# Final RMS norm split over the Scalar, GpSimd and Vector engines

A Trainium2 kernel in raw Bass, reviewed for correctness before it was run.

## The reference

~~~python
import jax, jax.numpy as jnp
from jax import lax
import numpy as np
D_MODEL = 1024
BATCH = 1
SEQ = 128
DEPTH = 1
DEC_BATCH = 1
DEC_SEQ = 512
PAST_LEN = 256
GRID_W = 64
D_CONV = 512
CONV_K = 31
D_MLSTM = 512
N_HEADS = 4
HEAD_DIM = D_MLSTM // N_HEADS
CHUNK = 64
N_GROUPS = 4
EXPERTS_PER_GROUP = 4
N_EXPERTS = N_GROUPS * EXPERTS_PER_GROUP
TOP_K_IN_GROUP = 2
D_EXPERT = 256
N_ADA = 6
EPS = 1e-6
N_IN = 2 * D_CONV + 4 * D_MLSTM + 4 * N_HEADS + 2 * D_MODEL
kernel_name = 'hybrid_conv_mlstm_hmoe_diffusion_step'
def _in_splits():
    s0 = D_CONV
    s1 = 2 * D_CONV
    s2 = s1 + D_MLSTM
    s3 = s2 + D_MLSTM
    s4 = s3 + D_MLSTM
    s5 = s4 + D_MLSTM
    s6 = s5 + 4 * N_HEADS
    s7 = s6 + D_MODEL
    return [s0, s1, s2, s3, s4, s5, s6, s7]
def rms_norm(x, g):
    x32 = x.astype(jnp.float32)
    y = x32 * lax.rsqrt(jnp.mean(x32 * x32, axis=-1, keepdims=True) + EPS)
    return (y * g.astype(jnp.float32)).astype(x.dtype)
def layer_norm(x, g, b):
    x32 = x.astype(jnp.float32)
    mu = jnp.mean(x32, axis=-1, keepdims=True)
    xc = x32 - mu
    y = xc * lax.rsqrt(jnp.mean(xc * xc, axis=-1, keepdims=True) + EPS)
    return (y * g.astype(jnp.float32) + b.astype(jnp.float32)).astype(x.dtype)
def depthwise_conv(u, w, b, grid_w):
    B, T, C = u.shape
    if grid_w is not None:
        rows = T // grid_w
        u = u.reshape(B * rows, grid_w, C)
    y = lax.conv_general_dilated(
        u, w[:, None, :].astype(u.dtype), window_strides=(1,),
        padding=[(CONV_K // 2, CONV_K // 2)],
        dimension_numbers=('NWC', 'WIO', 'NWC'), feature_group_count=C)
    return (y + b.astype(y.dtype)).reshape(B, T, C)
def mlstm_dir(q, k, v, i_pre, f_pre, C0, n0, m0):
    B, H, T, Dh = q.shape
    nc = T // CHUNK
    q = q.astype(jnp.float32) * (HEAD_DIM ** -0.5)
    k = k.astype(jnp.float32)
    v = v.astype(jnp.float32)
    li = i_pre.astype(jnp.float32)
    lf = jax.nn.log_sigmoid(f_pre.astype(jnp.float32))
    def chunks(a):
        return jnp.moveaxis(a.reshape(a.shape[:2] + (nc, CHUNK) + a.shape[3:]), 2, 0)
    causal = jnp.tril(jnp.ones((CHUNK, CHUNK), dtype=bool))
    def step(carry, xs):
        C, n, m = carry
        qc, kc, vc, ic, lfc = xs
        bcum = jnp.cumsum(lfc, axis=-1)
        dmat = bcum[..., :, None] - bcum[..., None, :] + ic[..., None, :]
        dmat = jnp.where(causal, dmat, -jnp.inf)
        m_inter = bcum + m[..., None]
        m_t = jnp.maximum(m_inter, jnp.max(dmat, axis=-1))
        w_intra = jnp.exp(dmat - m_t[..., None])
        w_inter = jnp.exp(m_inter - m_t)
        s = jnp.einsum('bhtd,bhsd->bhts', qc, kc) * w_intra
        num = jnp.einsum('bhts,bhsd->bhtd', s, vc) + w_inter[..., None] * jnp.einsum('bhtd,bhde->bhte', qc, C)
        den = jnp.sum(s, axis=-1) + w_inter * jnp.einsum('bhtd,bhd->bht', qc, n)
        h = num / jnp.maximum(jnp.abs(den), jnp.exp(-m_t))[..., None]
        b_last = bcum[..., -1]
        g = b_last[..., None] - bcum + ic
        m_new = jnp.maximum(b_last + m, jnp.max(g, axis=-1))
        wk = jnp.exp(g - m_new[..., None])
        decay = jnp.exp(b_last + m - m_new)
        C_new = decay[..., None, None] * C + jnp.einsum('bhs,bhsd,bhse->bhde', wk, kc, vc)
        n_new = decay[..., None] * n + jnp.einsum('bhs,bhsd->bhd', wk, kc)
        return (C_new, n_new, m_new), h
    init = (C0.astype(jnp.float32), n0.astype(jnp.float32), m0.astype(jnp.float32))
    (C, n, m), h = lax.scan(step, init, (chunks(q), chunks(k), chunks(v), chunks(li), chunks(lf)))
    h = jnp.moveaxis(h, 0, 2).reshape(B, H, T, Dh)
    return h, (C, n, m)
def bi_mlstm(q, k, v, ig, fg, C0, n0, m0):
    hf, (Cf, nf, mf) = mlstm_dir(q, k, v, ig[:, 0], fg[:, 0], C0[:, 0], n0[:, 0], m0[:, 0])
    flip = lambda a: jnp.flip(a, axis=2)
    hb, (Cb, nb, mb) = mlstm_dir(flip(q), flip(k), flip(v), flip(ig[:, 1]), flip(fg[:, 1]),
                                 C0[:, 1], n0[:, 1], m0[:, 1])
    h = hf + flip(hb)
    return h, (jnp.stack([Cf, Cb], axis=1), jnp.stack([nf, nb], axis=1), jnp.stack([mf, mb], axis=1))
def hier_moe(h, p):
    B, T, D = h.shape
    x = h.reshape(B * T, D)
    gl = (x @ p['w_rg']).astype(jnp.float32) + p['b_rg'].astype(jnp.float32)
    gp = jax.nn.softmax(gl, axis=-1)
    gp_sel, gsel = lax.top_k(gp, 1)
    el = (x @ p['w_re']).astype(jnp.float32) + p['b_re'].astype(jnp.float32)
    el = el.reshape(-1, N_GROUPS, EXPERTS_PER_GROUP)
    el_sel = jnp.take_along_axis(el, gsel[:, :, None], axis=1)[:, 0]
    ep = jax.nn.softmax(el_sel, axis=-1)
    topv, topi = lax.top_k(ep, TOP_K_IN_GROUP)
    topv = topv / jnp.sum(topv, axis=-1, keepdims=True)
    weights = gp_sel * topv
    idx = gsel * EXPERTS_PER_GROUP + topi
    combine = jnp.einsum('nk,nke->ne', weights, jax.nn.one_hot(idx, N_EXPERTS, dtype=jnp.float32))
    combine = combine.astype(h.dtype)
    g = jnp.einsum('nd,edf->nef', x, p['w_e_gate'])
    u = jnp.einsum('nd,edf->nef', x, p['w_e_up'])
    act = jax.nn.silu(g) * u * combine[:, :, None]
    out = jnp.einsum('nef,efd->nd', act, p['w_e_down'])
    return out.reshape(B, T, D)
def trunk_layer(x, mod, C0, n0, m0, grid_w, p):
    B, T, _ = x.shape
    shift1, scale1, gate1, shift2, scale2, gate2 = (mod[:, i, None, :] for i in range(N_ADA))
    h = rms_norm(x, p['norm1_g']) * (1 + scale1) + shift1
    z = h @ p['w_in'] + p['b_in']
    a, ga, q, k, v, o, g_if, g_ma, g_mb = jnp.split(z, _in_splits(), axis=-1)
    u = a * jax.nn.sigmoid(ga)
    u = depthwise_conv(u, p['w_dw'], p['b_dw'], grid_w)
    u = jax.nn.silu(layer_norm(u, p['conv_ln_g'], p['conv_ln_b']))
    br_a = u @ p['w_conv_out']
    to_heads = lambda t: t.reshape(B, T, N_HEADS, HEAD_DIM).transpose(0, 2, 1, 3)
    g_if = (g_if.reshape(B, T, 2, 2, N_HEADS) + p['b_gates']).transpose(0, 2, 3, 4, 1)
    hm, st = bi_mlstm(to_heads(q), to_heads(k), to_heads(v), g_if[:, :, 0], g_if[:, :, 1], C0, n0, m0)
    hm = hm * lax.rsqrt(jnp.mean(hm * hm, axis=-1, keepdims=True) + EPS)
    hm = hm.transpose(0, 2, 1, 3).reshape(B, T, D_MLSTM) * p['mlstm_hn_g'].astype(jnp.float32)
    hm = (jax.nn.sigmoid(o.astype(jnp.float32)) * hm).astype(x.dtype)
    br_b = hm @ p['w_mlstm_out']
    mixed = (jax.nn.sigmoid(g_ma) * br_a + jax.nn.sigmoid(g_mb) * br_b) @ p['w_o']
    x = x + gate1 * mixed
    h2 = rms_norm(x, p['norm2_g']) * (1 + scale2) + shift2
    x = x + gate2 * hier_moe(h2, p)
    return x, st
def setup_inputs(seed: int = 0) -> dict:
    key = jax.random.key(seed)
    ks = jax.random.split(key, 32)
    nrm = lambda k, shape, s: jax.random.normal(k, shape, jnp.float32) * s
    D = D_MODEL
    f_bias = jnp.linspace(3.0, 6.0, N_HEADS, dtype=jnp.float32)
    gate_sel = jnp.array([0.0, 1.0], jnp.float32)[None, None, :, None]
    b_gates = nrm(ks[12], (DEPTH, 2, 2, N_HEADS), 0.1) + gate_sel * f_bias
    return {
        'x_prompt': nrm(ks[0], (BATCH, SEQ, D), 1.0),
        'x_sample': nrm(ks[1], (DEC_BATCH, DEC_SEQ, D), 1.0),
        'state_C': nrm(ks[2], (DEC_BATCH, DEPTH, 2, N_HEADS, HEAD_DIM, HEAD_DIM), 0.3),
        'state_n': nrm(ks[3], (DEC_BATCH, DEPTH, 2, N_HEADS, HEAD_DIM), 0.3),
        'state_m': nrm(ks[4], (DEC_BATCH, DEPTH, 2, N_HEADS), 0.5),
        'c': nrm(ks[5], (DEC_BATCH, D), 1.0),
        'c_ctx': nrm(ks[6], (D,), 1.0),
        'norm1_g': 1.0 + nrm(ks[7], (DEPTH, D), 0.05),
        'w_ada': nrm(ks[8], (DEPTH, D, N_ADA * D), 0.5 * D ** -0.5),
        'b_ada': nrm(ks[9], (DEPTH, N_ADA * D), 0.02),
        'w_in': nrm(ks[10], (DEPTH, D, N_IN), D ** -0.5),
        'b_in': nrm(ks[11], (DEPTH, N_IN), 0.02),
        'b_gates': b_gates,
        'w_dw': nrm(ks[13], (DEPTH, CONV_K, D_CONV), CONV_K ** -0.5),
        'b_dw': nrm(ks[14], (DEPTH, D_CONV), 0.02),
        'conv_ln_g': 1.0 + nrm(ks[15], (DEPTH, D_CONV), 0.05),
        'conv_ln_b': nrm(ks[16], (DEPTH, D_CONV), 0.02),
        'w_conv_out': nrm(ks[17], (DEPTH, D_CONV, D), D_CONV ** -0.5),
        'mlstm_hn_g': 1.0 + nrm(ks[18], (DEPTH, D_MLSTM), 0.05),
        'w_mlstm_out': nrm(ks[19], (DEPTH, D_MLSTM, D), D_MLSTM ** -0.5),
        'w_o': nrm(ks[20], (DEPTH, D, D), D ** -0.5),
        'norm2_g': 1.0 + nrm(ks[21], (DEPTH, D), 0.05),
        'w_rg': nrm(ks[22], (DEPTH, D, N_GROUPS), D ** -0.5),
        'b_rg': nrm(ks[23], (DEPTH, N_GROUPS), 0.01),
        'w_re': nrm(ks[24], (DEPTH, D, N_EXPERTS), D ** -0.5),
        'b_re': nrm(ks[25], (DEPTH, N_EXPERTS), 0.01),
        'w_e_gate': nrm(ks[26], (DEPTH, N_EXPERTS, D, D_EXPERT), D ** -0.5),
        'w_e_up': nrm(ks[27], (DEPTH, N_EXPERTS, D, D_EXPERT), D ** -0.5),
        'w_e_down': nrm(ks[28], (DEPTH, N_EXPERTS, D_EXPERT, D), D_EXPERT ** -0.5),
        'norm_final_g': 1.0 + nrm(ks[29], (D,), 0.05),
    }
def reference(x_prompt, x_sample, state_C, state_n, state_m, c, c_ctx, norm1_g, w_ada, b_ada,
              w_in, b_in, b_gates, w_dw, b_dw, conv_ln_g, conv_ln_b, w_conv_out, mlstm_hn_g,
              w_mlstm_out, w_o, norm2_g, w_rg, b_rg, w_re, b_re, w_e_gate, w_e_up, w_e_down,
              norm_final_g):
    B = x_prompt.shape[0]
    zC = jnp.zeros((B, 2, N_HEADS, HEAD_DIM, HEAD_DIM), jnp.float32)
    zn = jnp.zeros((B, 2, N_HEADS, HEAD_DIM), jnp.float32)
    zm = jnp.zeros((B, 2, N_HEADS), jnp.float32)
    xp, xs = x_prompt, x_sample
    new_C, new_n, new_m = [], [], []
    for l in range(DEPTH):
        p = {
            'norm1_g': norm1_g[l], 'w_in': w_in[l], 'b_in': b_in[l], 'b_gates': b_gates[l],
            'w_dw': w_dw[l], 'b_dw': b_dw[l], 'conv_ln_g': conv_ln_g[l], 'conv_ln_b': conv_ln_b[l],
            'w_conv_out': w_conv_out[l], 'mlstm_hn_g': mlstm_hn_g[l], 'w_mlstm_out': w_mlstm_out[l],
            'w_o': w_o[l], 'norm2_g': norm2_g[l], 'w_rg': w_rg[l], 'b_rg': b_rg[l], 'w_re': w_re[l],
            'b_re': b_re[l], 'w_e_gate': w_e_gate[l], 'w_e_up': w_e_up[l], 'w_e_down': w_e_down[l],
        }
        mod_ctx = (jax.nn.silu(c_ctx)[None, :] @ w_ada[l] + b_ada[l]).reshape(1, N_ADA, D_MODEL)
        mod_lat = (jax.nn.silu(c) @ w_ada[l] + b_ada[l]).reshape(-1, N_ADA, D_MODEL)
        xp, (Cl, nl, ml) = trunk_layer(xp, mod_ctx, zC, zn, zm, None, p)
        new_C.append(Cl)
        new_n.append(nl)
        new_m.append(ml)
        xs, _ = trunk_layer(xs, mod_lat, state_C[:, l], state_n[:, l], state_m[:, l], GRID_W, p)
    new_state_C = jnp.stack(new_C, axis=1)
    new_state_n = jnp.stack(new_n, axis=1)
    new_state_m = jnp.stack(new_m, axis=1)
    y_prompt = rms_norm(xp, norm_final_g)
    y_sample = rms_norm(xs, norm_final_g)
    return (y_prompt, y_sample, new_state_C, new_state_n, new_state_m)
_drawn_inputs = setup_inputs
def setup_inputs(seed=0):
    import zlib
    import numpy as np
    out = dict(_drawn_inputs(seed))
    spreads = {}
    factors = {'state_C': 8.0,
     'state_n': 8.0,
     'state_m': 8.0,
     'b_dw': 8.0,
     'conv_ln_g': 6.649,
     'conv_ln_b': 7.014,
     'mlstm_hn_g': 8.0,
     'norm2_g': 2.88,
     'b_rg': 8.0,
     'b_re': 7.197}
    for name, (base, spread) in spreads.items():
        noise = np.random.default_rng([zlib.crc32(name.encode()), seed]).standard_normal(out[name].shape)
        drawn = base * np.exp(spread * noise) if base else spread * noise
        out[name] = __import__('jax').numpy.asarray(drawn.astype(out[name].dtype))
    for name, factor in factors.items():
        out[name] = (out[name] * factor).astype(out[name].dtype)
    return out
~~~

## The kernel before

This version passed the check below.

Parts that the change does not touch are left out, as marked.

~~~python
from contextlib import ExitStack
import concourse.bass as bass
from concourse import mybir
P = 128
D = 1024
KT = D // P
TP, TL = 128, 512
T = TP + TL
NT = T // P
HALF = T // 2
H, HD = 4, 128
DI = H * HD
CT = DI // P
CK = 31
PADW = CK // 2
GW = 64
ROWS = TL // GW
PITCH = GW + PADW
U0 = PADW
U1 = PADW + TP + PADW
UW = U1 + ROWS * PITCH
YW = UW - 2 * PADW
NE, GE, NG = 16, 4, 4
DE = 256
CAP = P
OVER = 9
HEAD = 10
PSUM_TAPS = (CK, CK, CK, CK - HEAD)
NB = NE + OVER
NS = NB + NB % 2
FILL = (NS - NE) // 2
EMPTY = 16
LOOP_AT = 13
POOL_LOOP_AT = 11
SP_LOOP_AT = 15
THREE_UNTIL = POOL_LOOP_AT
FEWER = 2
CH = 2048
RING = 4
NGRP, GRP = 4, 32
NRAW_ADA = 8
EPS = 1e-6
QS = HD ** -0.5
NEG = -1e30
F32, F32R, BF16, I32 = mybir.dt.float32, mybir.dt.float32r, mybir.dt.bfloat16, mybir.dt.int32
ALU = mybir.AluOpType
ACT = mybir.ActivationFunctionType
AX = mybir.AxisListType.X
MUL, ADD, SUB, MAX, MIN = ALU.mult, ALU.add, ALU.subtract, ALU.max, ALU.min
V_CTX, V_C, V_G1, V_BSH, V_BSC, V_BA, V_BGA, V_BQ, V_BK, V_BV, V_BO, V_BMA, V_BMB, V_BDW, V_LG, V_LB, V_HN, NV = (
    0, 8, 16, 24, 32, 40, 44, 48, 52, 56, 60, 64, 72, 80, 84, 88, 92, 96)
C_A, C_GA, C_Q, C_K, C_V, C_O, C_IF = 0, 512, 1024, 1536, 2048, 2560, 3072
C_MA, C_MB = C_IF + 16, C_IF + 16 + D
# ... lines 54 to 77 left out
UNITS = units()
G0 = len(UNITS)
WCOL = {"a": C_A, "ga": C_GA, "q": C_Q, "k": C_K, "v": C_V, "o": C_O, "gma": C_MA, "gmb": C_MB}
ZKINDS = tuple(WCOL)
# ... lines 82 to 94 left out
INPUT_AT = {0: (0,), 1: (1, 2), 2: (3, 4)}
SPLIT_H = {3: 0, 4: 1, 6: 2, 7: 3}
FIRST = (NRAW_ADA, NRAW_ADA + 1)
TILES, TILES_OF = psum_tiles()
TILE_AT = {m: n for n, m in enumerate(TILES)}
UNIT_AT = {m: n for n, m in enumerate(UNITS)}
def halved(g):
    return sum(kind != "ada" for kind, _ in UNITS[:g + 1])
LOW_BY_DVE = tuple(UNIT_AT["gma", i] + 2 for i in range(4))
LOW_PARTS = 4
EARLY_LOW = (NRAW_ADA, NRAW_ADA + 1)
LOAD_ORDER = (0, 1, 2, 3, 4, 8, 5, 6, 7) + tuple(range(9, G0))
# ... lines 107 to 110 left out
LATE_LOW = tuple(g for g in range(UNIT_AT["o", 0] + 1, G0) if UNITS[g][0] != "ada")
def chunk_order(first):
    return [0, 1, 2, 3, 4] if first == 0 else [0, 4, 3, 2, 1]
def build(nc, a, out):
    top = ExitStack()
    block_stack = ExitStack()
    def sem(name):
        return top.enter_context(nc.semaphore(name))
    def keep(name, shape, dt=F32):
        return top.enter_context(nc.sbuf_tensor(name, shape, dt))
    mod_d = nc.dram_tensor("mod_d", [2 * NGRP, 4 * D], F32, kind="Internal").ap()
    h2_d = nc.dram_tensor("h2_d", [T, D], F32, kind="Internal").ap()
    mod2_d = nc.dram_tensor("mod2_d", [2, 4 * D], F32, kind="Internal").ap()
    y_d = nc.dram_tensor("y_d", [NS * CAP, D], F32, kind="Internal").ap()
# ... lines 125 to 138 left out
    m0 = keep("m0", [64, 1])
    rms = keep("rms", [P, 32])
    bqs = keep("bqs", [P, CT])
    lgs = keep("lgs", [P, CT])
    K = 1024
    spans = []
    def place(name, at, shape, dt=F32):
        with ExitStack() as s:
            if at:
                s.enter_context(nc.sbuf_tensor(f"gap_{name}", [P, int(at)], mybir.dt.uint8))
            t = s.enter_context(nc.sbuf_tensor(name, shape, dt))
# ... lines 150 to 257 left out
    bg2 = place("bg2", R0 + 5 * K, [P, 2, D])
    gfb = place("gfb", R0 + 13 * K, [P, D])
    ya = place("ya", 20 * K, [P, NT, D])
    yo = place("yo", 60 * K, [P, NT, D])
    fsq = place("fsq", 84 * K, [P, D])
    hsqr = place("hsqr", 76 * K, [P, D])
    plane = lambda n, w: r1[:, n, 0:NT * w].rearrange("p (t w) -> p t w", w=w)
    rexp = [plane(0, NG), plane(1, 1)]
    psum = top.enter_context(nc.psum_tensor("psum", [P, 8, 512], F32))
# ... lines 267 to 287 left out
    gate_in, wg_hi, wg_lo = sem("gate_in"), sem("wg_hi"), sem("wg_lo")
    tiny_done, mods_in = sem("tiny_done"), sem("mods_in")
    mod_st = sem("mod_st")
    h_hi, h_lo = sem("h_hi"), sem("h_lo")
    h_mod = sem("h_mod")
    u_done = sem("u_done")
    turn_done, turn_free = sem("turn_done"), sem("turn_free")
    gsum_done = sem("gsum_done")
    gate_abs, gate_ln, gate_max = sem("gate_abs"), sem("gate_ln"), sem("gate_max")
    gate_rows, gate_pe, gate_tables = sem("gate_rows"), sem("gate_pe"), sem("gate_tables")
    r_done = sem("r_done")
    st_done, st_free = sem("st_done"), sem("st_free")
    w_done = sem("w_done")
    p_done = sem("p_done")
    mm_done = sem("mm_done")
    t_done = sem("t_done")
    num_done = sem("num_done")
    cout_st, m_st = sem("cout_st"), sem("m_st")
    hn_inv, hn_rstd, hn_scaled, hn_pe, hmt_done = (
        sem(n) for n in ("hn_inv", "hn_rstd", "hn_scaled", "hn_pe", "hmt_done"))
    o_done = sem("o_done")
    conv_step, ln_pe, ln_cent, ln_sq, ln_inv, ln_rstd, ln_norm, ln_y = (
        sem(n) for n in ("conv_step", "ln_pe", "ln_cent", "ln_sq", "ln_inv", "ln_rstd", "ln_norm", "ln_y"))
    sga_done = sem("sga_done")
    b_hi, b_lo = sem("b_hi"), sem("b_lo")
    ab_done, ab_free = sem("ab_done"), sem("ab_free")
    m_sum, m_hi, m_lo = sem("m_sum"), sem("m_hi"), sem("m_lo")
    mrow_in, mrow_done, mod2_st = sem("mrow_in"), sem("mrow_done"), sem("mod2_st")
    mod_in, gate2_in = sem("mod_in"), sem("gate2_in")
    lgt_pe, lgt_done = sem("lgt_pe"), sem("lgt_done")
    x2_in, x2_done = sem("x2_in"), sem("x2_done")
    wo_done, wo_free = sem("wo_done"), sem("wo_free")
    h2_ss, h2_inv, h2_rstd, h2_dve, h2_pe, h2_ev, lg_done = (
        sem(n) for n in ("h2_ss", "h2_inv", "h2_rstd", "h2_dve", "h2_pe", "h2_ev", "lg_done"))
    h2_st = sem("h2_st")
    rt_x, rt_exp, rt_pe = sem("rt_x"), sem("rt_exp"), sem("rt_pe")
    picked, hots, slots, tables = sem("picked"), sem("hots"), sem("slots"), sem("tables")
    e_hi, e_lo, d_hi, d_lo, e_used = (sem(n) for n in ("e_hi", "e_lo", "d_hi", "d_lo", "e_used"))
    slot_set = sem("slot_set")
    xg_in = [sem(f"xg_in{i}") for i in range(2)]
    xt_done, x_hi, x_lo = sem("xt_done"), sem("x_hi"), sem("x_lo")
    gu_done, sil_done, act_done, at_done, a_hi, a_lo = (
        sem(n) for n in ("gu_done", "sil_done", "act_done", "at_done", "a_hi", "a_lo"))
    y_act, y_dve = sem("y_act"), sem("y_dve")
    y_st = [sem(f"y_st{i}") for i in range(2)]
    yg_in = [sem(f"yg_in{i}") for i in range(NT)]
    f_gated, f_sum, f_ss, f_inv, f_rstd, f_out = (
        sem(n) for n in ("f_gated", "f_sum", "f_ss", "f_inv", "f_rstd", "f_out"))
    f_st = sem("f_st")
    VROWS = [(V_CTX, a["c_ctx"]), (V_C, a["c"][0]), (V_G1, a["norm1_g"][0]),
             (V_BSH, a["b_ada"][0, 0:2 * D]), (V_BA, a["b_in"][0, C_A:C_Q]), (V_BQ, a["b_in"][0, C_Q:C_IF]),
             (V_BMA, a["b_in"][0, C_MA:C_MB + D]), (V_BDW, a["b_dw"][0]), (V_LG, a["conv_ln_g"][0]),
             (V_LB, a["conv_ln_b"][0]), (V_HN, a["mlstm_hn_g"][0])]
    def wsrc(kind, i):
        if kind == "ada":
            return a["w_ada"][0, :, i * 256:(i + 1) * 256].rearrange("(k p) n -> p k n", p=P)
        if kind in WCOL:
            c = WCOL[kind] + i * 256
            return a["w_in"][0, :, c:c + 256].rearrange("(k p) n -> p k n", p=P)
        if kind in ("wc", "wm"):
            w = a["w_conv_out" if kind == "wc" else "w_mlstm_out"]
            return w[0, :, i * 512:(i + 1) * 512].rearrange("(k p) n -> p k n", p=P)
        return a["w_o"][0, :, i * 256:(i + 1) * 256].rearrange("(k p) n -> p k n", p=P)
    def chunk(t, slot, rows):
        return t[:, slot, :].rearrange("p (k n) -> p k n", k=rows)
    def lat(plane, width):
        return conv[:, plane, width:width + ROWS * PITCH].rearrange("p (r w) -> p r w", w=PITCH)[:, :, 0:GW]
    def ab_bank(n):
        return 2 * ((len(TILES) + n) % 2)
    def head_psum(h):
        at = (6, 4)[h % 2] * 512
        return flat[:, at:at + T]
    def accp(c):
        return (4, 5, 0, 1)[c]
    CHAINS = [(h, d) for h in range(H) for d in range(2)]
    hooks = {}
    def raw_landed(eng, g):
        if RING <= g < NRAW_ADA:
            eng.wait_ge(more_in[g % RING], 16)
        else:
            eng.wait_ge(raw_in[g % RING], 16 * loads_of_slot(g))
    VEC_IN = 16 * (len(VROWS) - 1)
    GATE_IN = 16 * 8 + 32
    def chunk_used(eng, g):
        kind, i = UNITS[g]
        if TILES_OF[g]:
            eng.wait_ge(z_done, TILES_OF[g][-1][0] + 1)
        elif kind in ("wc", "wm"):
            eng.wait_ge(ab_done, 8 * (i + 1))
        else:
            eng.wait_ge(wo_done, NT * (i // 2 + 1))
    def with_high(pe, dst, terms):
        for k, (lh, ll, rh) in enumerate(terms):
            pe.matmul(dst, lh, rh, start=(k == 0), stop=False)
# ... lines 382 to 389 left out
    def h2_out(act, t):
        if t >= 2:
            act.wait_ge(lgt_pe, t - 1)
        for q in range(2):
            act.wait_ge(h2_pe, 2 * t + q + 1)
            act.activation(h2t[:, t % 2, 4 * q:4 * q + 4, :],
                           psum[:, 5 + q, :].rearrange("p (k n) -> p k n", k=4), ACT.Copy).then_inc(h2_ev, 1)
    def logits_out(act, t):
        act.wait_ge(lgt_pe, t + 1)
        act.activation(lgt[:, t, :], psum[:, 4, 0:P], ACT.Copy).then_inc(lgt_done, 1)
    def routing(dve, then):
        rf = r1[:, :, :].rearrange("p a b -> p (a b)")
# ... lines 402 to 428 left out
        W = NT * NE
# ... lines 430 to 526 left out
            pool.indirect_dma_start(out=xg[:, s, :], out_offset=None, in_=h2_d,
                                    in_offset=bass.IndirectOffsetOnAxis(ap=index, axis=0),
                                    bounds_check=T - 1, oob_is_err=False).then_inc(xg_in[s], 16)
        def known_gather(b):
            if b >= 2:
                pool.wait_ge(xt_done, 2 * b - 2)
            gather(b % 2, slot_i[:, b:b + 1])
        def counted_gather(s, b):
            pool.wait_ge(xt_done, 2 * b - 2)
            carry(1, slot_i[:, 0:1])
            pool.tensor_copy(slot_b[:, s:s + 1], slot_i[:, bass.ds(b, 1)]).then_inc(slot_set, 1)
            pool.wait_ge(slot_set, b - (POOL_LOOP_AT + 2))
            carry(0, slot_b[:, s:s + 1])
            gather(s, slot_b[:, s:s + 1])
        def low(s, b):
            pool.wait_ge(d_hi, b + 1)
            n = buffer(b, s)
            pool.tensor_tensor(down_l[n][:, :], down_raw[n][:, :], down_h[:, s, :].bitcast(F32), SUB).then_inc(d_lo, 1)
        for b in range(3):
            known_gather(b)
        for b in range(POOL_LOOP_AT):
            known_gather(b + 3)
            low(b % 2, b)
        pairs = pair_count(pool)
        with pool.Fori(POOL_LOOP_AT // 2, pairs - 2) as p:
            for b, s, _ in pair_slots(p):
                counted_gather(1 - s, b + 3)
                low(s, b)
        counted_gather(0, 2 * pairs)
        low(1, 2 * pairs - 3)
        low(0, 2 * pairs - 2)
        low(1, 2 * pairs - 1)
        pool.wait_ge(y_st[0], 16 * (pairs + 1 + FILL))
        pool.wait_ge(y_st[1], 16 * (pairs + FILL))
        carry(2, row_i[:, 0, 0:1])
        def rows_of(t, i):
            if i:
                pool.wait_ge(yg_in[t], 16)
            pool.indirect_dma_start(out=ya[:, t, :], out_offset=None, in_=y_d,
                                    in_offset=bass.IndirectOffsetOnAxis(ap=row_i[:, t, i:i + 1], axis=0),
                                    bounds_check=NS * CAP - 1, compute_op=ADD if i else ALU.bypass).then_inc(yg_in[t], 16)
        for t in range(NT + 1):
            if t < NT:
                rows_of(t, 0)
            if t:
                rows_of(t - 1, 1)
    block = top.enter_context(nc.Block())
    @block.sync
    def _(sp):
        def gate_inputs():
            sp.wait_ge(consts, 6)
            for d in range(2):
                for f in range(2):
                    rows = slice(32 * d, 32 * d + H)
                    c = C_IF + 8 * d + 4 * f
                    sp.dma_start(gbias[rows, 2 * f:2 * f + 1], a["b_in"][0, c:c + H].rearrange("(h o) -> h o", o=1)).then_inc(gate_in, 16)
                    sp.dma_start(gbias[rows, 2 * f + 1:2 * f + 2], a["b_gates"][0, d, f].rearrange("(h o) -> h o", o=1)).then_inc(gate_in, 16)
                sp.dma_start(m0[rows, :], a["state_m"][0, 0, d].rearrange("(h o) -> h o", o=1)).then_inc(gate_in, 16)
        for t in range(NT):
            src = a["x_prompt"][0] if t == 0 else a["x_sample"][0, (t - 1) * P:t * P, :]
            sp.dma_start(x5[:, t, :], src).then_inc(x_in[t], 16)
        for g in LOAD_ORDER:
            kind, i = UNITS[g]
            src = wsrc(kind, i)
            if RING <= g < NRAW_ADA:
                sp.dma_start(chunk(w_more, g % RING, src.shape[1]), src).then_inc(more_in[g % RING], 16)
                continue
            if g >= NRAW_ADA:
                chunk_used(sp, g - (NRAW_ADA if g < NRAW_ADA + RING else RING))
            sp.dma_start(chunk(w_raw, g % RING, src.shape[1]), src).then_inc(raw_in[g % RING], 16)
            if g == NRAW_ADA + RING - 1:
                gate_inputs()
            n = g - 2 * NRAW_ADA
            if 0 <= n < NS - NE:
                sp.dma_start(y_d[(NE + n) * CAP:(NE + n + 1) * CAP, :],
                             a["x_sample"][0, (n % (NT - 1)) * P:(n % (NT - 1) + 1) * P, :]).then_inc(y_st[n % 2], 16)
            if g >= NRAW_ADA + RING and UNITS[g - RING][0] == "ada":
                ada = UNITS[g - RING][1]
                sp.wait_ge(z_free, TILE_AT["ada", ada] + 1)
                for v in range(2):
                    sp.dma_start(mod_d[NGRP * v:NGRP * (v + 1), (ada - 8) * 256:(ada - 7) * 256],
                                 modrow[v:P:GRP, :]).then_inc(mod_st, 16)
        def gate_up(b, s, pick):
            n = buffer(b, s)
            for c, name in enumerate(("w_e_gate", "w_e_up")):
                if isinstance(b, int) and b < 3:
                    if n == 2:
                        sp.wait_ge(wo_done, 2 * NT)
                    else:
                        chunk_used(sp, G0 - RING + 2 * n + c)
                else:
                    sp.wait_ge(gu_done, b - 2 if isinstance(b, int) and b <= THREE_UNTIL + 1 else b - 1)
                dst, landed = (third_raw[:, c, :], more_in[c]) if n == 2 else (w_raw[:, 2 * n + c, :], raw_in[2 * n + c])
# ... lines 620 to 659 left out
        for t in range(NT):
            sp.wait_ge(f_out, t + 1)
            dst = out["y_prompt"][0] if t == 0 else out["y_sample"][0, (t - 1) * P:t * P, :]
            sp.dma_start(dst, yo[:, t, :]).then_inc(f_st, 16)
        sp.wait_ge(f_st, 16 * NT)
    @block.gpsimd
# ... lines 666 to 702 left out
    def _(pe):
# ... lines 704 to 877 left out
        STEP_AT = (2, 3, 5, 6)
# ... lines 879 to 1085 left out
    def _(act):
        def raw_hi(g):
            raw_landed(act, g)
            if g < NRAW_ADA + RING:
                chunk_used(act, g - RING)
            act.activation(w_h[:, g % RING, :], w_raw[:, g % RING, :], ACT.Copy).then_inc(hi_done, 1)
        pair = lambda tile, rows=slice(0, P): psum[rows, bank_of(tile):bank_of(tile) + 2, 0:HALF]
        halves = lambda ap: ap.rearrange("p (q n) -> p q n", q=2)
# ... lines 1094 to 1102 left out
        for t in range(NT):
            act.wait_ge(x_in[t], 16)
            act.activation(junk[:, t, :], x5[:, t, :], ACT.Square, accum_out=rms[:, t:t + 1]).then_inc(x_ss, 1)
        act.wait_ge(cols_done, 1)
        act.wait_ge(x_inv, 1)
        act.activation(rms[:, 8:8 + NT], rms[:, 8:8 + NT], ACT.Sqrt).then_inc(x_rstd, 1)
        def gate_weights():
            act.wait_ge(consts, 6)
            act.wait_ge(gw_in, 16)
            for d in range(2):
                for f in range(2):
                    act.activation(wgh[:, :, 64 * f + 32 * d:64 * f + 32 * d + H],
                                   wgr[:, :, 8 * d + 4 * f:8 * d + 4 * f + H], ACT.Copy).then_inc(wg_hi, 1)
        def input_turned(t):
            for q in range(2):
                n = 2 * t + q
                act.wait_ge(xt_turned, n + 1)
                act.activation(xt[:, 4 * q:4 * q + 4, t * P:(t + 1) * P],
                               psum[:, 2 + n % 2, :].rearrange("p (k n) -> p k n", k=4), ACT.Copy).then_inc(xt_free, 1)
        def load_state(ci):
            h, d = CHAINS[ci]
# ... lines 1124 to 1127 left out
        def turned(kind, h):
# ... lines 1129 to 1131 left out
            dst = vtok[:, h, :, 0:HD] if kind == "v" else ktok[:, h, :, :]
            act.activation(dst, src, ACT.Copy).then_inc(turn_free, 1)
        def gates():
            act.wait_ge(gate_abs, 1)
            act.activation(gz[0:64, 2, :], gz[0:64, 2, :], ACT.Exp, scale=-1.0).then_inc(act_step, 1)
            act.wait_ge(act_step, 1)
            act.activation(gz[0:64, 2, :], gz[0:64, 2, :], ACT.Ln, bias=1.0).then_inc(gate_ln, 1)
        def gates2():
# ... lines 1140 to 1143 left out
            act.activation(gz[64:128, 4, :], gz[0:64, 1, :], ACT.Exp)
            act.activation(gz[0:64, 3, :], gz[0:64, 3, :], ACT.Exp, scale=-1.0).then_inc(gate_rows, 1)
        def state_out(ci):
            h, d = CHAINS[ci]
# ... lines 1148 to 1151 left out
        def high_part(g, part):
            cols = slice(part * (CH // 2), (part + 1) * (CH // 2))
            raw_landed(act, g)
            act.activation(w_h[:, g % RING, cols], w_raw[:, g % RING, cols],
                           ACT.Copy).then_inc(hi_done if part else hi_part, 1)
        def state_share(ci, i):
            h, d = CHAINS[ci]
            n, c, col = NT * ci + i, chunk_order(d)[i], 4 * d + h
            act.wait_ge(mm_done, n + 1)
            act.wait_ge(num_done, n)
            act.activation(inter[:, :], psum[:, 7, 0:HD + 1], ACT.Copy,
                           scale=tokg[:, 1, c, col:col + 1]).then_inc(t_done, 1)
        def chain(ci):
            h, d = CHAINS[ci]
# ... lines 1166 to 1178 left out
            if d == 0:
                act.wait_ge(st_done, h + 1)
                if h:
                    act.wait_ge(p_done, 2 * NT * h)
                act.activation(st[:, :], flat[:, 6 * 512:6 * 512 + T], ACT.Copy).then_inc(st_free, 1)
            for i in range(NT - 1):
                if i:
# ... lines 1186 to 1198 left out
        def evacuate(tile, kind, i):
# ... lines 1200 to 1212 left out
            if (kind, i) == ("gmb", 7):
                act.wait_ge(ln_y, CT)
                act.wait_ge(o_done, H)
                for c in range(CT):
                    act.wait_ge(h_free, c + 1)
                    act.activation(hh[:, c, 0:TP], conv[:, accp(c), 0:TP], ACT.Copy)
                    act.activation(hh[:, c, TP:T].rearrange("p (r w) -> p r w", w=GW), lat(accp(c), U1 - U0), ACT.Copy).then_inc(b_hi, 1)
                for h in range(H):
                    if CT + h < KT - 1:
                        act.wait_ge(h_free, CT + h + 1)
                    else:
                        act.wait_ge(z_done, tile + 1)
                    act.activation(hh[:, CT + h, :], hmt[:, h, :], ACT.Copy).then_inc(b_hi, 1)
            act.wait_ge(z_done, tile + 1)
            bias = lambda base: vcol[:, base + i:base + i + 1]
            def z(dst, func, base, **more):
                act.activation(halves(dst), pair(tile), func, bias=bias(base), **more).then_inc(z_free, 1)
            if kind == "ada":
# ... lines 1231 to 1234 left out
                src = psum[:, tile % 2 if tile < NRAW_ADA else bank_of(tile), 0:256]
                act.activation(modrow[:, :], src, ACT.Copy).then_inc(z_free, 1)
            elif kind == "ga":
                if i >= 2:
# ... lines 1239 to 1242 left out
            elif kind == "gate":
# ... lines 1244 to 1246 left out
                act.activation(halves(gz[0:64, 1, :]), pair(tile, slice(64, P)), ACT.Identity,
                               bias=gsum[:, 1:2]).then_inc(z_free, 1)
                act.activation(vtok[:, :, :, HD], ones[:, 0:H * NT].rearrange("p (h t) -> p h t", h=H), ACT.Copy)
            elif kind == "v":
                if i >= 2:
# ... lines 1252 to 1260 left out
            elif kind == "q":
                act.wait_ge(u_done, CT)
                act.activation(halves(qt[:, i, :]), pair(tile), ACT.Identity, bias=bqs[:, i:i + 1],
                               scale=QS).then_inc(z_free, 1)
                if i == 0:
                    turned("k", H - 1)
# ... lines 1267 to 1269 left out
            elif kind == "o":
# ... lines 1271 to 1273 left out
                for h in ((), (0, 1), (2, 3), ())[i]:
                    act.wait_ge(hn_pe, h + 1)
                    act.activation(hmt[:, h, :], head_psum(h), ACT.Copy,
                                   scale=vcol[:, V_HN + h:V_HN + h + 1]).then_inc(hmt_done, 1)
                if i == 3:
                    act.activation(sga[:, :, :], sga[:, :, :], ACT.Sigmoid).then_inc(sga_done, 1)
            elif kind == "gmb":
# ... lines 1281 to 1288 left out
                if i == 3:
                    act.wait_ge(ln_inv, 1)
                    act.activation(lnr[:, :], lnr[:, :], ACT.Sqrt).then_inc(ln_rstd, 1)
                    for c in range(CT):
                        act.wait_ge(ln_norm, c + 1)
                        act.activation(conv[:, accp(c), 0:YW], conv[:, accp(c), 0:YW], ACT.Silu,
                                       bias=vcol[:, V_LB + c:V_LB + c + 1], scale=vcol[:, V_LG + c:V_LG + c + 1]).then_inc(ln_y, 1)
        for g, (kind, i) in enumerate(UNITS):
            if NRAW_ADA + 2 <= g + 2 < G0 and kind != "wm" and UNITS[g + 2][0] != "ada" and g + 2 not in LOW_BY_DVE:
# ... lines 1298 to 1302 left out
            if g < NRAW_ADA:
                act.wait_ge(tiny_done, g + 1)
                act.activation(mods[:, g, :], psum[:, g % 2, 256:260], ACT.Copy).then_inc(mods_in, 1)
            if g == NRAW_ADA - 3:
                raw_hi(EARLY_LOW[0])
            if g in SPLIT_H:
                for k in range(2 * SPLIT_H[g], 2 * SPLIT_H[g] + 2):
                    act.wait_ge(h_mod, k + 1)
                    act.activation(hh[:, k, :], xt[:, k, :], ACT.Copy).then_inc(h_hi, 1)
            if g == NRAW_ADA - 1:
                raw_hi(EARLY_LOW[1])
# ... lines 1314 to 1328 left out
            if kind == "wc":
                for m in range(4 * i, 4 * i + 4):
                    act.wait_ge(m_sum, m + 1)
                    act.activation(mh[:, m, :], mrg[:, m % 2, 0, :], ACT.Copy).then_inc(m_hi, 1)
                if i == 1:
                    act.wait_ge(ab_done, 16)
# ... lines 1335 to 1337 left out
        def w_hi(s, b, u, c):
            n = buffer(b, s)
            landed = 16 * loads(b, s, u)
            if c == 2:
                act.wait_ge(down_in[n], landed + 16 * (n == 2))
                act.activation(down_h[:, s, :], down_raw[n][:, :], ACT.Copy).then_inc(d_hi, 1)
            else:
                if n == 2:
                    act.wait_ge(more_in[c], landed + 16)
                else:
                    act.wait_ge(raw_in[2 * n + c], landed + 16 * loads_of_slot(G0 + 2 * n + c) - 16)
                act.activation(w_h[:, 2 * s + c, :], raw_of(b, s, c), ACT.Copy).then_inc(e_hi, 1)
        for t in range(NT):
            act.wait_ge(x2_done, t + 1)
            act.activation(hsqr[:, :], x2[:, t, :], ACT.Square, accum_out=rms[:, 16 + t:17 + t]).then_inc(h2_ss, 1)
            act.wait_ge(h2_inv, t + 1)
            act.activation(rms[:, 24 + t:25 + t], rms[:, 24 + t:25 + t], ACT.Sqrt).then_inc(h2_rstd, 1)
            if t >= 2:
                h2_out(act, t - 2)
# ... lines 1357 to 1363 left out
        load_mod(act, 3, bg2, gate2_in)
        act.dma_start(gfb[:, :], a["norm_final_g"].rearrange("(o n) -> o n", o=1).to_broadcast([P, D])).then_inc(gate2_in, 16)
        for c in range(2):
            w_hi(0, 0, 0, c)
# ... lines 1368 to 1371 left out
        def x_high(s, b, q, first=False):
# ... lines 1373 to 1375 left out
            act.activation(xh[:, s, 4 * q:4 * q + 4, :], psum[:, 2 + q, :].rearrange("p (k n) -> p k n", k=4),
                           ACT.Copy).then_inc(x_hi, 1)
        def a_high(b, first=False):
            act.wait_ge(at_done, b + 1)
            if not first:
                act.wait_ge(e_used, b)
            act.activation(ah[:, :, :], psum[:, 4, 0:DE].rearrange("p (j n) -> p j n", j=2), ACT.Copy).then_inc(a_hi, 1)
        def y_left(s, j, b, first=False):
            act.wait_ge(e_used, b + 1)
            if not first:
                act.wait_ge(y_st[s], 16 * (j + FILL))
            act.activation(yy[:, s, 0:512], psum[:, 5, :], ACT.Copy).then_inc(y_act, 1)
        def store_y(s, b):
            act.wait_ge(y_act, b + 1)
            act.wait_ge(y_dve, b + 1)
            rows = slice(b * CAP, (b + 1) * CAP) if isinstance(b, int) else bass.ds(b * CAP, CAP)
            act.dma_start(y_d[rows, :], yy[:, s, :]).then_inc(y_st[s], 16)
        for q in range(2):
            x_high(0, 0, q, True)
        def slot(b, s, u, last=False):
            early = b if isinstance(b, int) else 2
            if early > 0:
                a_high(b - 1, early == 1)
            if not last:
                for q in range(2):
                    x_high(1 - s, b + 1, q, early == 0)
            if early >= 2:
                store_y(s, b - 2)
            if not last:
                for c in range(2):
                    w_hi(1 - s, b + 1, u + s, c)
            act.wait_ge(gu_done, b + 1)
            if early > 0:
                act.wait_ge(act_done, b)
            act.activation(sil[:, :], psum[:, s, 0:DE], ACT.Silu).then_inc(sil_done, 1)
            w_hi(s, b, u, 2)
            if early > 0:
                y_left(1 - s, u - 1 + s, b - 1, early == 1)
        for b in range(LOOP_AT):
            slot(b, b % 2, b // 2)
        pairs = pair_count(act)
        with act.Fori(LOOP_AT // 2, pairs - 1) as p:
            for one in pair_slots(p):
                slot(*one)
        slot(*pair_slots(pairs - 1)[0])
        slot(*pair_slots(pairs - 1)[1], last=True)
        a_high(2 * pairs)
        store_y(1, 2 * pairs - 1)
        y_left(0, pairs, 2 * pairs)
        store_y(0, 2 * pairs)
        for t in range(NT):
            act.wait_ge(f_sum, t + 1)
            act.activation(fsq[:, :], yo[:, t, :], ACT.Square, accum_out=rms[:, t:t + 1]).then_inc(f_ss, 1)
            act.wait_ge(f_inv, t + 1)
            act.activation(rms[:, 8 + t:9 + t], rms[:, 8 + t:9 + t], ACT.Sqrt).then_inc(f_rstd, 1)
        act.wait_ge(cout_st, 32 * len(CHAINS))
        act.wait_ge(m_st, 32)
    @block.vector
    def _(dve):
        steps = [0]
        def then(ins):
            steps[0] += 1
            ins.then_inc(dve_step, 1)
            dve.wait_ge(dve_step, steps[0])
        dve.memset(cs[:, :, :], 0.0).then_inc(zeroed, 1)
        dve.wait_ge(consts, 2)
        dve.tensor_reduce(pick[:, :], ident[:, :].rearrange("p (j v) -> p v j", j=NGRP), AX, ADD).then_inc(pick_done, 1)
        dve.wait_ge(pe_start, 2)
        dve.tensor_copy(vcol[:, :], psum[:, 6, 128:128 + NV])
        dve.tensor_copy(taps[:, :], psum[:, 6, 256:256 + CK * CT]).then_inc(cols_done, 1)
        dve.wait_ge(cols_done, 1)
        dve.tensor_scalar(bqs[:, :], vcol[:, V_BQ:V_BQ + CT], QS, None, MUL)
        dve.wait_ge(x_ss, NT)
        then(dve.tensor_scalar(rms[:, 8:8 + NT], rms[:, 0:NT], 1.0 / D, EPS, MUL, ADD))
        dve.reciprocal(rms[:, 8:8 + NT], rms[:, 8:8 + NT]).then_inc(x_inv, 1)
        dve.wait_ge(x_rstd, 1)
        for t in range(NT):
            dve.tensor_scalar(x5[:, t, :], x5[:, t, :], rms[:, 8 + t:9 + t], None, MUL).then_inc(x_scaled, 1)
        def early_low(n):
            g = EARLY_LOW[n]
            dve.wait_ge(hi_done, halved(g))
            dve.tensor_tensor(w_l[:, g % RING, :], w_raw[:, g % RING, :], w_h[:, g % RING, :].bitcast(F32),
                              SUB).then_inc(lo_early, 1)
        dve.wait_ge(xt_free, 2 * NT)
        for i in range(KT // 2):
            if i == 3:
                early_low(0)
            ks = slice(2 * i, 2 * i + 2)
            dve.wait_ge(mods_in, 2 * i + 2)
            vec = lambda base: vcol[:, base + 2 * i:base + 2 * i + 2].unsqueeze(2).to_broadcast([P, 2, 2])
            two = lambda n: mods[:, n, :].rearrange("p (k v) -> p k v", k=2)
            dve.tensor_tensor(sh1[:, ks, :], two(2 * i), vec(V_BSH), ADD)
            then(dve.tensor_tensor(sc1[:, ks, :], two(2 * i + 1), vec(V_BSC), ADD))
            then(dve.scalar_tensor_tensor(out=sc1[:, ks, :], in0=sc1[:, ks, :], scalar=1.0, in1=vec(V_G1),
                                          op0=ADD, op1=MUL))
            for k in range(2 * i, 2 * i + 2):
                for v, cols in ((0, slice(0, TP)), (1, slice(TP, T))):
                    ins = dve.tensor_scalar(xt[:, k, cols], xt[:, k, cols], sc1[:, k, v:v + 1], sh1[:, k, v:v + 1], MUL, ADD)
                ins.then_inc(h_mod, 1)
            for k in range(2 * i, 2 * i + 2):
                dve.wait_ge(h_hi, k + 1)
                dve.tensor_tensor(hl[:, k, :], xt[:, k, :], hh[:, k, :].bitcast(F32), SUB).then_inc(h_lo, 1)
# ... lines 1478 to 1569 left out
        NSTEP = NT * len(CHAINS)
        TAPS_IN = [0]
# ... lines 1572 to 1689 left out
        LOW_AFTER_MERGE = {0: ("wc", 1), 1: ("wm", 1), 5: ("wo", 0), 6: ("wo", 1)}
# ... lines 1691 to 1731 left out
        for t in range(NT):
            add_mixed(NT + t)
            v = min(t, 1)
            dve.wait_ge(h2_ss, t + 1)
            then(dve.tensor_scalar(rms[:, 24 + t:25 + t], rms[:, 16 + t:17 + t], 1.0 / D, EPS, MUL, ADD))
            dve.reciprocal(rms[:, 24 + t:25 + t], rms[:, 24 + t:25 + t]).then_inc(h2_inv, 1)
            dve.wait_ge(h2_rstd, t + 1)
            then(dve.scalar_tensor_tensor(out=h2[:, t, :], in0=x2[:, t, :], scalar=rms[:, 24 + t:25 + t],
                                          in1=bsc[:, v, :], op0=MUL, op1=MUL))
            dve.tensor_tensor(h2[:, t, :], h2[:, t, :], bsh[:, v, :], ADD).then_inc(h2_dve, 1)
# ... lines 1742 to 1769 left out
        def slot(b, s, u, last=False):
            early = b if isinstance(b, int) else 2
            if early > 0:
                a_low(b - 1)
            if not last:
                for q in range(2):
                    x_low(1 - s, b + 1, q)
                w_lo(1 - s, b + 1, 0)
            dve.wait_ge(sil_done, b + 1)
            if early > 0:
                dve.wait_ge(at_done, b)
            weight = wslot[:, b:b + 1] if isinstance(b, int) else wslot[:, bass.ds(b, 1)]
            dve.scalar_tensor_tensor(out=act_[:, :], in0=psum[:, s, DE:2 * DE], scalar=weight, in1=sil[:, :],
                                     op0=MUL, op1=MUL).then_inc(act_done, 1)
            if not last:
                w_lo(1 - s, b + 1, 1)
            if early > 0:
                y_right(1 - s, u - 1 + s, b - 1, early == 1)
        for b in range(LOOP_AT):
            slot(b, b % 2, b // 2)
        pairs = pair_count(dve)
        with dve.Fori(LOOP_AT // 2, pairs - 1) as p:
            for one in pair_slots(p):
                slot(*one)
        slot(*pair_slots(pairs - 1)[0])
        slot(*pair_slots(pairs - 1)[1], last=True)
        a_low(2 * pairs)
        dve.wait_ge(d_hi, 2 * pairs + 1)
        dve.tensor_tensor(down_l[0][:, :], down_raw[0][:, :], down_h[:, 0, :].bitcast(F32), SUB).then_inc(d_lo, 1)
        y_right(0, pairs, 2 * pairs)
        dve.wait_ge(gate2_in, 48)
        def last_norm(t):
            dve.wait_ge(f_rstd, t + 1)
            dve.scalar_tensor_tensor(out=yo[:, t, :], in0=yo[:, t, :], scalar=rms[:, 8 + t:9 + t], in1=gfb[:, :],
                                     op0=MUL, op1=MUL).then_inc(f_out, 1)
        for t in range(NT + 1):
            if t < NT:
                dve.wait_ge(yg_in[t], 32)
                dve.tensor_tensor(yo[:, t, :], ya[:, t, :], bg2[:, min(t, 1), :], MUL).then_inc(f_gated, 1)
            if t:
                dve.wait_ge(f_ss, t)
                then(dve.tensor_scalar(rms[:, 7 + t:8 + t], rms[:, t - 1:t], 1.0 / D, EPS, MUL, ADD))
                dve.reciprocal(rms[:, 7 + t:8 + t], rms[:, 7 + t:8 + t]).then_inc(f_inv, 1)
            if t < NT:
                dve.wait_ge(f_gated, t + 1)
                dve.tensor_tensor(yo[:, t, :], yo[:, t, :], x2[:, t, :], ADD).then_inc(f_sum, 1)
            if t:
                last_norm(t - 1)
    top.close()
_INS = ["x_prompt", "x_sample", "state_C", "state_n", "state_m", "c", "c_ctx", "norm1_g", "w_ada", "b_ada", "w_in", "b_in",
        "b_gates", "w_dw", "b_dw", "conv_ln_g", "conv_ln_b", "w_conv_out", "mlstm_hn_g", "w_mlstm_out", "w_o", "norm2_g",
        "w_rg", "b_rg", "w_re", "b_re", "w_e_gate", "w_e_up", "w_e_down", "norm_final_g"]
_OUTS = [("y_prompt", (1, TP, D)), ("y_sample", (1, TL, D)), ("new_C", (1, 1, 2, H, HD, HD)), ("new_n", (1, 1, 2, H, HD)),
         ("new_m", (1, 1, 2, H))]
def kernel(**inputs):
    import numpy as np
    import concourse.bacc as bacc
    from concourse.bass_utils import run_bass_kernel_spmd
    nc = bacc.Bacc("TRN2", target_bir_lowering=False, num_devices=1)
    arrays, a, out = {}, {}, {}
    for name in _INS:
        x = np.ascontiguousarray(inputs[name])
        arrays[f"in_{name}"] = x
        a[name] = nc.dram_tensor(f"in_{name}", x.shape, mybir.dt.from_np(x.dtype), kind="ExternalInput").ap()
    for name, shape in _OUTS:
        out[name] = nc.dram_tensor(f"out_{name}", shape, F32, kind="ExternalOutput").ap()
    build(nc, a, out)
    r = run_bass_kernel_spmd(nc, [arrays], core_ids=[0])
    return tuple(r.results[0][f"out_{name}"] for name, _ in _OUTS)
~~~

## The change

The closing normalisation used to end with one Vector-engine pass per token tile that multiplied by both the reciprocal RMS and the final gain. For the first four tiles the change moves that pass off the Vector engine: the Scalar engine multiplies `yo` by its per-row `rstd` and signals a new semaphore `f_scaled`, and GpSimd, free once its last gathers are issued, multiplies by `gfb` and signals `f_out`. The last tile keeps the single fused Vector instruction, so the tail stays short.

~~~diff
--- before.py
+++ after.py
@@ -330,10 +330,10 @@
         sem(n) for n in ("gu_done", "sil_done", "act_done", "at_done", "a_hi", "a_lo"))
     y_act, y_dve = sem("y_act"), sem("y_dve")
     y_st = [sem(f"y_st{i}") for i in range(2)]
     yg_in = [sem(f"yg_in{i}") for i in range(NT)]
-    f_gated, f_sum, f_ss, f_inv, f_rstd, f_out = (
-        sem(n) for n in ("f_gated", "f_sum", "f_ss", "f_inv", "f_rstd", "f_out"))
+    f_scaled, f_gated, f_sum, f_ss, f_inv, f_rstd, f_out = (
+        sem(n) for n in ("f_scaled", "f_gated", "f_sum", "f_ss", "f_inv", "f_rstd", "f_out"))
     f_st = sem("f_st")
     VROWS = [(V_CTX, a["c_ctx"]), (V_C, a["c"][0]), (V_G1, a["norm1_g"][0]),
              (V_BSH, a["b_ada"][0, 0:2 * D]), (V_BA, a["b_in"][0, C_A:C_Q]), (V_BQ, a["b_in"][0, C_Q:C_IF]),
              (V_BMA, a["b_in"][0, C_MA:C_MB + D]), (V_BDW, a["b_dw"][0]), (V_LG, a["conv_ln_g"][0]),
@@ -569,8 +569,11 @@
             if t < NT:
                 rows_of(t, 0)
             if t:
                 rows_of(t - 1, 1)
+        for t in range(NT - 1):
+            pool.wait_ge(f_scaled, t + 1)
+            pool.tensor_tensor(yo[:, t, :], yo[:, t, :], gfb[:, :], MUL).then_inc(f_out, 1)
     block = top.enter_context(nc.Block())
     @block.sync
     def _(sp):
         def gate_inputs():
@@ -1427,8 +1430,11 @@
             act.wait_ge(f_sum, t + 1)
             act.activation(fsq[:, :], yo[:, t, :], ACT.Square, accum_out=rms[:, t:t + 1]).then_inc(f_ss, 1)
             act.wait_ge(f_inv, t + 1)
             act.activation(rms[:, 8 + t:9 + t], rms[:, 8 + t:9 + t], ACT.Sqrt).then_inc(f_rstd, 1)
+            if t < NT - 1:
+                act.wait_ge(f_rstd, t + 1)
+                act.activation(yo[:, t, :], yo[:, t, :], ACT.Copy, scale=rms[:, 8 + t:9 + t]).then_inc(f_scaled, 1)
         act.wait_ge(cout_st, 32 * len(CHAINS))
         act.wait_ge(m_st, 32)
     @block.vector
     def _(dve):
@@ -1812,9 +1818,9 @@
                 dve.reciprocal(rms[:, 7 + t:8 + t], rms[:, 7 + t:8 + t]).then_inc(f_inv, 1)
             if t < NT:
                 dve.wait_ge(f_gated, t + 1)
                 dve.tensor_tensor(yo[:, t, :], yo[:, t, :], x2[:, t, :], ADD).then_inc(f_sum, 1)
-            if t:
+            if t == NT:
                 last_norm(t - 1)
     top.close()
 _INS = ["x_prompt", "x_sample", "state_C", "state_n", "state_m", "c", "c_ctx", "norm1_g", "w_ada", "b_ada", "w_in", "b_in",
         "b_gates", "w_dw", "b_dw", "conv_ln_g", "conv_ln_b", "w_conv_out", "mlstm_hn_g", "w_mlstm_out", "w_o", "norm2_g",
~~~

## The check

The check is the build for the chip, then a run in the instruction-level simulator with its race detector on. The run must end, and the outputs must be finite and agree with the reference within bounds. The ways it can end:

A. it passes
B. a data race: two accesses to the same memory (SBUF, PSUM or DRAM) that nothing orders, a PSUM bank conflict among them
C. a semaphore race: a wait that different increments can meet, or an increment or clear that is not ordered with a wait and can change what the wait sees
D. deadlock or hang: instructions wait on each other for ever, whether the build finds the cycle, the simulator stops, or the run times out
E. NaN or inf turns up in an output or on the way
F. wrong values: finite, but they differ from the reference by more than the check allows
G. a read of memory that was never written or still holds another tile's data, or an access out of bounds
H. the build refuses the kernel: no space, an operand or instruction that the hardware rules do not allow, or a check of the builder such as low-precision accumulation
I. the chip stops the program with an error

## The review, before the run

**`f_out`: the place that deserves the least trust.** Before the change all five increments came from one engine, in tile order, so `sp.wait_ge(f_out, t + 1)` meant that tiles 0 to t were finished. Now four come from GpSimd (`pool.tensor_tensor(yo[:, t, :], yo[:, t, :], gfb[:, :], MUL).then_inc(f_out, 1)`). The fifth comes from DVE through `last_norm(4)`, under `if t == NT`. The total is still 5, so the last wait is met.

The question is whether the DVE increment is ordered after the fourth GpSimd one.
- `last_norm(4)` waits on `f_rstd >= 5`.
- ACT raises that after `f_sum >= 5`, its Square, and `f_inv >= 5`.
- ACT has by then issued the scale of tile 3, but in its closing loop it never waits on GpSimd. DVE does not either.
- No path leads from GpSimd's multiply of tile 3 to the DVE increment.

So `f_out >= 4` can be met by three GpSimd increments plus the DVE one. SP would then send `yo[:, 3, :]` while GpSimd is reading or rewriting it. With no ordering at all, even the lower thresholds are ambiguous.

The timing is close. The Trainium skill's GPSIMD Engine Reference measures a two-input fp32 add of 2048 elements at about 4.5 µs, which is roughly 2.2 µs for 1024 here. GpSimd enters its loop only after issuing the last gather, so four tiles take about 9 µs. The competing chain is one gather, two DVE adds or multiplies, a Square, small statistics and the final DVE pass. That is around 7 µs, so the DVE increment can land between GpSimd's third and fourth.

The older `d_lo` also has a DVE increment after GpSimd's. There DVE has already passed the last slot's `y_right`, which must follow PE's use of the preceding down weights. `f_out` has no such link.

**Checked and found safe**
- `yo` from DVE to ACT: `act.wait_ge(f_sum, t + 1)` covers the Square. The in-place scale follows the Square through `f_ss`, DVE and `f_inv`.
- `rms[:, 8+t]` on ACT: the Sqrt result is guarded by the new `act.wait_ge(f_rstd, t + 1)`, so the same-engine read is ordered.
- `yo` from ACT to GpSimd: `f_scaled` has one producer, four increments and waits 1 to 4.
- `gfb` on GpSimd: DVE passed `dve.wait_ge(gate2_in, 48)` before `f_sum`, which precedes `f_scaled`. The load is therefore ordered transitively.
- Overlap of memory: `yo` spans 60K to 80K, `fsq` starts at 84K, and `ya` ends at 40K.
- Deadlock: GpSimd issues every gather before its first `f_scaled` wait. ACT's added wait is on its own Sqrt. Of ACT's signals the DVE loop depends on `f_ss` and `f_rstd` only, so no cycle appears.
- Legality: GpSimd touches only SBUF. `ACT.Copy` with a pointer scale is already used in `state_share`. One more semaphore fits.
- Numerics: `(yo * rstd) * g` in fp32 is the same product as before.

The same missing edge could instead be reported as a data race on `yo[:, 3, :]`. However, the ambiguous wait is upstream of that DMA read, and a wait that different increments can meet is itself what a race detector on semaphores looks for.

A 4, B 17, C 74, D 1, E 0.5, F 2, G 0.5, H 1, I 0.

Forecast: C

## The result

The version failed with a semaphore race.

~~~text
SemaphoreRace: DVE (I-8666) increments semaphore 253:f_out from 4 to 5 and is not ordered after SP (I-449)'s wait for it >= 1, which can be met by Pool (I-735) (incremented it to 1) and also by this update: on hardware the wait may pass after either.
~~~

## The repair

A later version passed the same check. Against the failing version:

~~~diff
--- before.py
+++ after.py
@@ -325,20 +325,20 @@
     e_hi, e_lo, d_hi, d_lo, e_used = (sem(n) for n in ("e_hi", "e_lo", "d_hi", "d_lo", "e_used"))
     slot_set = sem("slot_set")
     xg_in = [sem(f"xg_in{i}") for i in range(2)]
     xt_done, x_hi, x_lo = sem("xt_done"), sem("x_hi"), sem("x_lo")
     gu_done, sil_done, act_done, at_done, a_hi, a_lo = (
         sem(n) for n in ("gu_done", "sil_done", "act_done", "at_done", "a_hi", "a_lo"))
     y_act, y_dve = sem("y_act"), sem("y_dve")
     y_st = [sem(f"y_st{i}") for i in range(2)]
     yg_in = [sem(f"yg_in{i}") for i in range(NT)]
-    f_scaled, f_gated, f_sum, f_ss, f_inv, f_rstd, f_out = (
-        sem(n) for n in ("f_scaled", "f_gated", "f_sum", "f_ss", "f_inv", "f_rstd", "f_out"))
+    f_scaled, f_last, f_gated, f_sum, f_ss, f_inv, f_rstd, f_out = (
+        sem(n) for n in ("f_scaled", "f_last", "f_gated", "f_sum", "f_ss", "f_inv", "f_rstd", "f_out"))
     f_st = sem("f_st")
     VROWS = [(V_CTX, a["c_ctx"]), (V_C, a["c"][0]), (V_G1, a["norm1_g"][0]),
              (V_BSH, a["b_ada"][0, 0:2 * D]), (V_BA, a["b_in"][0, C_A:C_Q]), (V_BQ, a["b_in"][0, C_Q:C_IF]),
              (V_BMA, a["b_in"][0, C_MA:C_MB + D]), (V_BDW, a["b_dw"][0]), (V_LG, a["conv_ln_g"][0]),
              (V_LB, a["conv_ln_b"][0]), (V_HN, a["mlstm_hn_g"][0])]
     def wsrc(kind, i):
         if kind == "ada":
             return a["w_ada"][0, :, i * 256:(i + 1) * 256].rearrange("(k p) n -> p k n", p=P)
         if kind in WCOL:
@@ -655,19 +655,19 @@
             gate_up(b, b % 2, own(b))
             down_weights(b - 1, 1 - b % 2, own(b - 1))
         pairs = pair_count(sp)
         with sp.Fori(SP_LOOP_AT // 2, pairs) as p:
             for b, s, _ in pair_slots(p):
                 gate_up(b, s, by_table(b))
                 down_weights(b - 1, 1 - s, by_table(b - 1))
         down_weights(2 * pairs, 0, by_table(2 * pairs))
         for t in range(NT):
-            sp.wait_ge(f_out, t + 1)
+            sp.wait_ge(f_out if t < NT - 1 else f_last, t + 1 if t < NT - 1 else 1)
             dst = out["y_prompt"][0] if t == 0 else out["y_sample"][0, (t - 1) * P:t * P, :]
             sp.dma_start(dst, yo[:, t, :]).then_inc(f_st, 16)
         sp.wait_ge(f_st, 16 * NT)
     @block.gpsimd
     def _(pool):
         def diagonal(t):
             pool.affine_select(out=t[:, :], in_=t[:, :], compare_op=ALU.not_equal, fill=1.0, base=0,
                                pattern=[[-1, P]], channel_multiplier=1).then_inc(consts, 1)
         pool.memset(ident[:, :], 0.0).then_inc(consts, 1)
@@ -1801,19 +1801,19 @@
         slot(*pair_slots(pairs - 1)[1], last=True)
         a_low(2 * pairs)
         dve.wait_ge(d_hi, 2 * pairs + 1)
         dve.tensor_tensor(down_l[0][:, :], down_raw[0][:, :], down_h[:, 0, :].bitcast(F32), SUB).then_inc(d_lo, 1)
         y_right(0, pairs, 2 * pairs)
         dve.wait_ge(gate2_in, 48)
         def last_norm(t):
             dve.wait_ge(f_rstd, t + 1)
             dve.scalar_tensor_tensor(out=yo[:, t, :], in0=yo[:, t, :], scalar=rms[:, 8 + t:9 + t], in1=gfb[:, :],
-                                     op0=MUL, op1=MUL).then_inc(f_out, 1)
+                                     op0=MUL, op1=MUL).then_inc(f_last, 1)
         for t in range(NT + 1):
             if t < NT:
                 dve.wait_ge(yg_in[t], 32)
                 dve.tensor_tensor(yo[:, t, :], ya[:, t, :], bg2[:, min(t, 1), :], MUL).then_inc(f_gated, 1)
             if t:
                 dve.wait_ge(f_ss, t)
                 then(dve.tensor_scalar(rms[:, 7 + t:8 + t], rms[:, t - 1:t], 1.0 / D, EPS, MUL, ADD))
                 dve.reciprocal(rms[:, 7 + t:8 + t], rms[:, 7 + t:8 + t]).then_inc(f_inv, 1)
             if t < NT:
~~~

## Which parts matter

Each of these was run through the same check:

- only the part of the repair at lines 334 to 335 (from `f_scaled, f_gated, f_sum, f_ss, f_inv, f_rstd, f_out = (`) of the failing version: failed with a semaphore race, as before
- the repair without its part at lines 664 to 664 (from `sp.wait_ge(f_out, t + 1)`) of the failing version: deadlocked ("DeadlockException: Deadlock detected! / simulate(): machine quiescent with 5 timeline(s) still parked — deadlock: /   core 0 I-457: parked on SemWait { wait: SyncWait { sync_type: semaphore, id: 254, ant_name: Some("f_out"), wait_mode: sem_ge_imm, wait_value: Some(5), wait_reg: None }, receive_overhead_ns: 0 }")
- the repair without its part at lines 1810 to 1810 (from `op0=MUL, op1=MUL).then_inc(f_out, 1)`) of the failing version: failed with a semaphore race, as before

## Why

**The fault.** `f_out` counts finished tiles for SP, which waits with `sp.wait_ge(f_out, t + 1)` and then sends `yo[:, t, :]`. Such a count names a tile only if the increments arrive in tile order. Before the change, all five came from DVE's `last_norm`, in order.

After the change there are two producers. GpSimd raises it four times with `pool.tensor_tensor(yo[:, t, :], yo[:, t, :], gfb[:, :], MUL).then_inc(f_out, 1)`, for tiles 0 to 3. DVE raises it once, in `last_norm(4)`, reached through `if t == NT`. The total is still 5, so the count is right and only the order is missing.

**Why nothing orders them.** DVE's increment follows `dve.wait_ge(f_rstd, t + 1)` with t = 4, so it waits for `f_rstd >= 5`. ACT raises that from `f_sum` and `f_inv`, both of which DVE raises. DVE's own loop waits besides on `yg_in[t]`, `f_gated`, `f_ss` and, through `then`, its own `dve_step`. Of these, only `yg_in` comes from GpSimd, through gathers that stand before its multiply loop. No link leads from any GpSimd multiply, or from any SP wait, to the DVE increment.

**The message.** In the simulated run DVE's increment came last, "from 4 to 5", after all four of GpSimd's. The checker still objects, because nothing but timing put it there. SP's wait for `>= 1` was met by GpSimd, "and also by this update" could have been. The waits for 2, 3 and 4 have the same weakness by the code, though the message names only the first. The wait for 5 needs all five increments, so tile 4 itself could not be sent early.

**The repair.** It gives each producer its own counter. DVE's increment becomes `.then_inc(f_last, 1)`, and SP's wait becomes `sp.wait_ge(f_out if t < NT - 1 else f_last, t + 1 if t < NT - 1 else 1)`. `f_out` then has one producer, four increments in tile order and waits 1 to 4. `f_last` has one increment and one wait. This is a cure: each wait can now be met only by the write it stands for.

**What the runs of parts decide.**
- The declaration of `f_last` alone changes nothing; the semaphore race remains.
- Without the DVE line, `f_out` still has both producers, and the race is reported as before. SP's wait on `f_last` would also have no increment there, but the failure reported is the race.
- Without the SP line, the run deadlocks. In code order, GpSimd's loop raises `f_out` at most to 4, DVE's last instruction now raises `f_last`, and SP's fifth output trip waits for `f_out` to reach 5. No increment is left to meet it, and the tool shows that wait parked on value 5. The other parked timelines are not identified.

So the DVE line and the SP line are both needed. The declaration only supplies the name.

The ACT scale, `f_scaled`, the added `act.wait_ge(f_rstd, t + 1)` and the GpSimd multiply are not at fault; all stay in the version that passes. Making DVE wait for `f_out >= 4` before its increment would also order the producers, at the cost of stalling DVE. It was not run, and the evidence does not settle whether the checker would accept it.

## On a chip

Yes, if the DVE increment lands before one of GpSimd's four: SP's wait for a tile can then pass one increment early, and the DMA can send a row block of `yo` that GpSimd has not finished multiplying by the gain. This rests on the code, and on the Trainium skill's page "Trainium Architecture — The Big Picture", by which engines run in parallel and synchronise only through semaphores. No run on a chip is shown, and in the simulated run the order happened to be the harmless one.

## The review in hindsight

The review named the cause and the right letter. The deciding step was to look for a path from the GpSimd multiply to the DVE increment and find none: "No path leads from GpSimd's multiply of tile 3 to the DVE increment." The line before it, that DVE does not wait on GpSimd either, is too broad, since DVE waits on `yg_in[t]`; but those gathers stand before the multiplies, so the conclusion holds. Its remark that "even the lower thresholds are ambiguous" matches the message, which names the wait for `>= 1`.

One weak point is the timing argument. The statement "so the DVE increment can land between GpSimd's third and fourth" rests on a rough 9 µs against 7 µs, with the second figure not added up from anything quoted. The simulated run had DVE's increment fifth, "from 4 to 5". The forecast did not need that estimate: the missing wait is enough, whatever the durations.

## What to carry to other kernels

When part of a loop's work moves to another engine, list every producer of each semaphore that the loop raises. A correct total is not enough: if two engines raise one counter and no chain of waits orders them, a threshold that their increments can meet in different ways no longer names a particular piece of work. Give each producer its own semaphore and change the waiter in the same edit, since moving only the increment can leave a wait that is never met, as it did here. Do not rely on the order seen in one run; the checker objected although the increments came in the intended order.
